# A change to a kernel

A Trainium2 kernel in raw Bass. Each change is traced through the code before it is run; then its result is given, and at the end why.

## The inputs

From the reference program:

~~~python
D_MODEL = 1024
BATCH = 1
SEQ = 128
DEPTH = 2
DEC_BATCH = 1
DEC_SEQ = 512
PAST_LEN = 128
GRID_W = 64
ML_HEADS = 4
ML_HEAD_DIM = 128
ML_WIDTH = ML_HEADS * ML_HEAD_DIM
ML_CHUNK = 64
CV_WIDTH = 512
CV_TAPS = 3
NA_HEADS = 8
NA_HEAD_DIM = 64
NA_WIDTH = NA_HEADS * NA_HEAD_DIM
NA_WIN_ROWS = 8
NA_WIN_COLS = 16
NA_QBLOCK = 16
NA_KBAND = 32
N_BRANCH = 3
N_EXPERTS = 16
EC_CAPACITY_FACTOR = 2
MOE_FF = 1024
ROPE_BASE = 10000.0
NORM_EPS = 1e-6
PROJ_SIZES = (ML_WIDTH, ML_WIDTH, ML_WIDTH, ML_WIDTH, 2 * ML_HEADS, 2 * ML_HEADS,
              CV_WIDTH, CV_WIDTH, CV_WIDTH, NA_WIDTH, NA_WIDTH, NA_WIDTH, N_BRANCH * D_MODEL)
PROJ_WIDTH = sum(PROJ_SIZES)
kernel_name = 'hybrid_mlstm_conv_natten_ec_diffusion_step'
~~~

The reference program's inputs, by name, type and shape:

~~~text
x_prompt: float32 [1, 128, 1024]
x_sample: float32 [1, 512, 1024]
c: float32 [1, 1024]
cache_ctx_k: float32 [1, 2, 128, 8, 64]
cache_ctx_v: float32 [1, 2, 128, 8, 64]
state_mlstm_c: float32 [1, 2, 2, 4, 128, 128]
state_mlstm_n: float32 [1, 2, 2, 4, 128]
state_mlstm_m: float32 [1, 2, 2, 4]
c_ctx: float32 [1024]
ada_w: float32 [2, 1024, 6144]
ada_b: float32 [2, 6144]
norm1_g: float32 [2, 1024]
norm2_g: float32 [2, 1024]
w_in: float32 [2, 1024, 8208]
b_in: float32 [2, 8208]
ml_fbias: float32 [2, 2, 4]
ml_out_g: float32 [2, 512]
cv_w: float32 [2, 3, 512]
na_q_g: float32 [2, 64]
na_k_g: float32 [2, 64]
na_rpb: float32 [2, 8, 15, 31]
w_pa: float32 [2, 512, 1024]
w_pb: float32 [2, 512, 1024]
w_pc: float32 [2, 512, 1024]
w_o: float32 [2, 1024, 1024]
w_router: float32 [2, 1024, 16]
w_gate: float32 [2, 16, 1024, 1024]
w_up: float32 [2, 16, 1024, 1024]
w_down: float32 [2, 16, 1024, 1024]
~~~

## The kernel

This version passes the check below. Parts that the changes do not touch are left out, as marked.

~~~python
import concourse.bass as bass
from concourse import mybir
# ... lines 3 to 8 stand in the diff
P = 128
D = 1024
KD = D // P
DEPTH = 2
TP, TS = 128, 512
T = TP + TS
HALF = T // 2
NTILE = T // P
# ... lines 17 to 20 left out
WB = 512
KB = WB // P
NBLK, QB, KBAND = 4, 16, 32
NE, FF = 16, 1024
CAP_P, CAP_S = 2 * TP // NE, 2 * TS // NE
CAP = CAP_S + CAP_P
NPAIR = NE // 2
# ... lines 28 to 33 left out
C_CB, C_CC, C_CH = 2064, 2576, 3088
C_NQ, C_NK, C_NV, C_GT = 3600, 4112, 4624, 5136
PROJ = C_GT + 3 * D
# ... lines 37 to 39 left out
NPRM = Q_BV + 2 * WB
B_MQ, B_MK, B_MO, B_CB, B_CC, B_CH, B_NQ, B_NK, B_GT = 0, 4, 12, 16, 20, 24, 28, 32, 40
K_ID, K_ONE, K_BLK, K_ROT, K_COS, K_SIN = 0, 128, 256, 384, 512, 1024
# ... lines 43 to 55 stand in the diff
class Signal:
    def __init__(self, sem, per_layer, unit=1):
        self.sem, self.per_layer, self.unit = sem, per_layer, unit
    def at(self, l, k):
        return self.sem, (l * self.per_layer + k) * self.unit
# ... lines 61 to 73 stand in the diff
        par = sb("par", [P, NPRM])
        rowpar = sb("rowpar", [8, 4])
        silu_c = sb("silu_c", [P, KD, 2])
        mod = sb("mod", [P, 48, 2])
        a1 = sb("a1", [P, KD, 2])
        a2 = sb("a2", [P, KD, 2])
        eps = sb("eps", [P, 1])
        acol = sb("acol", [P, 2, NTILE, 8])
        wr = sb("wr", [P, KD, NE])
        wg16 = sb("wg16", [P, KD, 16])
        gq = sb("gq", [P, 1])
        rbias = sb("rbias", [8, 1])
        wend = sb("wend", [P, 8])
# ... lines 87 to 99 stand in the diff
            return a.rearrange("p (%s) -> p %s" % (" ".join(names), " ".join(names)),
                               **{c: s for c, s in zip(names, shape)})
        ident = cst[:, K_ID:K_ID + P]
        ones = cst[:, K_ONE:K_ONE + P]
        blkones = cst[:, K_BLK:K_BLK + P]
        rotate = cst[:, K_ROT:K_ROT + P]
        cosT = cst[:, K_COS:K_COS + TS]
        sinT = cst[:, K_SIN:K_SIN + TS]
        iota = cst[:, K_IOTA:K_IOTA + CAP_S]
        def tri(d):
            return cst[:, K_TRI + d * P:K_TRI + (d + 1) * P]
        Y_TOP = ARENA - KB * T
        y_ml = view(Y_TOP, KB, T)
        y_na = view(Y_TOP - KB * T, KB, T)
        y_cv = view(Y_TOP - 2 * KB * T, KB, T)
        mq = view(0, HM, T)
        mk = view(2560, HM, T)
        mv = view(5120, NTILE, WB)
# ... lines 118 to 141 left out
        cks = view(NA_C, KB, P)
# ... lines 143 to 145 left out
        assert NA_C + 2560 <= Y_TOP - KB * T
        cc_t = view(5120, KB, T)
        u_pad = view(7680, T + 4)
        conv_t = view(8324, T)
# ... lines 150 to 181 stand in the diff
        x_sq = signal("x_sq", 2 * KD)
        x_ss = signal("x_ss", 2)
        x_root = signal("x_root", 2)
# ... lines 185 to 247 left out
        pick_ready = signal("pick_ready", NPAIR)
        gated_ready = signal("gated_ready", NPAIR)
        scat_ps = signal("scat_ps", NPAIR)
        scat_ready = signal("scat_ready", NPAIR)
        gather_ps = signal("gather_ps", 3 * NPAIR)
        xg_ready = signal("xg_ready", 3 * NPAIR)
        up_ps = signal("up_ps", 2 * NE)
        silu_ready = signal("silu_ready", 2 * NE)
# ... lines 256 to 261 stand in the diff
        pe_passed = semaphore("pe_passed")
        dve_passed = semaphore("dve_passed")
        pool_passed = semaphore("pool_passed")
# ... lines 265 to 278 left out
        U_CV = unit("cv", 3 * KB)
        U_MG = unit("mg", 2 * 3 * KD)
        U_WO = unit("dve", KD)
# ... lines 282 to 290 left out
        def bank(u):
            return 2 * (u % 4)
# ... lines 293 to 301 left out
        SEG = [(0, TP), (TP, T)]
        steps = [(g, hd, d) for g in range(2) for hd in range(HM) for d in range(2)]
        e_before = [0]
        for g, _, _ in steps:
            e_before.append(e_before[-1] + (4 if g else 1))
        def stiles(g, d):
            if g == 0:
                return [(0, 0, P)]
            if d == 0:
# ... lines 311 to 316 stand in the diff
            def load(l, q, src, i=None, j=None):
                s = (q if i is None else j) % NSLOT
                before = l * SLOT_LAYER[s] + slot_uses(q)
                if i is not None:
                    before = before + i * (PAIR_CHUNKS // NSLOT)
                sp.wait_ge(slot_used[s], before + 1)
# ... lines 323 to 350 stand in the diff
            pool.dma_start(cst[:, :], const).then_inc(start_in, 16)
            pool.dma_start(silu_c[:, :, :], cond.rearrange("(k p) c -> p k c", p=P)).then_inc(start_in, 16)
            with pool.Fori(0, DEPTH) as l:
# ... lines 354 to 361 left out
                pool.sem_inc(pool_passed, 1)
                pool.dma_start(new_m[l, 0:HM, :], rowM[0:HM, 0, TP - 1:TP]).then_inc(state_out.sem, 16)
                pool.dma_start(new_m[l, HM:8, :], rowM[HM:8, 1, 0:1]).then_inc(state_out.sem, 16)
                pool.wait_ge(*state_copied.at(l, 8))
                pool.sem_inc(pool_passed, 1)
                pool.dma_start(new_cn[l, :, :, :].rearrange("g d v -> d g v"), cout).then_inc(state_out.sem, 16)
                pool.wait_ge(*h_done.at(l, 16))
                pool.sem_inc(pool_passed, 1)
                pool.dma_start(cks[:, :, :], ckT[l, :, :].rearrange("(j p) t -> p j t", p=P)).then_inc(ctx_in.sem, 16)
                pool.dma_start(cvs, cv[l, :, :]).then_inc(ctx_in.sem, 16)
                for t in range(NTILE):
                    pool.wait_ge(*nv_staged.at(l, t + 1))
                    pool.sem_inc(pool_passed, 1)
                    if t == 0:
                        pool.wait_ge(*head_normed.at(l, 12))
                        pool.sem_inc(pool_passed, 1)
# ... lines 378 to 386 left out
                pool.sem_inc(pool_passed, 1)
# ... lines 388 to 400 left out
                for s in range(8):
# ... lines 402 to 408 left out
                    if 1 <= s <= 6:
                        pool.wait_ge(*score_max.at(l, s + 2))
                        pool.sem_inc(pool_passed, 1)
                        bias_load(s + 1)
                    if s in (3, 5):
                        pool.wait_ge(*att_ps.at(l, (s - 1) // 2 + 1))
                        pool.sem_inc(pool_passed, 1)
# ... lines 416 to 424 left out
        def _(pe):
            def chunk(l, q, n, i=None, j=None):
                s = (q if i is None else j) % NSLOT
                before = l * SLOT_LAYER[s] + slot_uses(q)
                if i is not None:
                    before = before + i * (PAIR_CHUNKS // NSLOT)
                pe.wait_ge(slot_landed[s], (before + 1) * 16)
                return s, ring[:, s, :].rearrange("p (k n) -> p k n", n=n)
# ... lines 433 to 435 left out
            def tile_unit(l, u, weights, acts, nk):
                free_unit(l, u)
                for half in range(2):
                    for k in range(nk):
                        last = pe.matmul(ps[:, bank(u) + half, 0:HALF], weights(k),
# ... lines 441 to 464 stand in the diff
                    pe.wait_ge(*emptied(l, u0 - HM + i))
                    pe.matmul(ps[:, bank(u0 + i), :], rotate, src[:, i, TP:T], start=True, stop=True)\
                        .then_inc(unit_full.sem, 1)
            def head_sums(l, u0, n0, lhs, tmp):
                for i in range(KB):
# ... lines 470 to 483 stand in the diff
                    for half in range(2):
                        last = pe.matmul(ps[:, 2 + half, 0:HALF], ones, h[:, k, half * HALF:(half + 1) * HALF],
                                         start=(k == 0), stop=(k == KD - 1))
                last.then_inc(x_ss.sem, 1)
            def mlstm(l):
                def scores(s):
# ... lines 490 to 493 left out
                    lo, hi = SEG[g]
# ... lines 495 to 498 left out
                def broadcasts(s):
                    g, hd, d = steps[s]
                    lo, hi = SEG[g]
# ... lines 502 to 508 left out
                def sums(s):
                    g, hd, d = steps[s]
                    lo, hi = SEG[g]
# ... lines 512 to 552 left out
            def attention(l):
# ... lines 554 to 572 left out
                def outputs(s):
# ... lines 574 to 576 left out
                    def turn(a):
                        r = 4 * s + a
                        pe.wait_ge(*prob_ready.at(l, r + 1))
                        if r >= 2:
                            pe.wait_ge(*probT_ready.at(l, r - 1))
                        for i in range(nt):
                            last = pe.transpose(ps[:, 4 + r % 2, i * P:(i + 1) * P],
                                                prob[:, s % 2, a, i * P:(i + 1) * P], ident)
                        last.then_inc(probT_ps.sem, 1)
# ... lines 586 to 612 left out
                for s in range(10):
                    if s == 2:
                        pe.wait_ge(*ctx_in.at(l, 2))
                    scores(s)
                    if s:
# ... lines 618 to 631 stand in the diff
                        pe.wait_ge(*yml_ready.at(l, KB))
                    if b == 1:
# ... lines 634 to 655 stand in the diff
                for t in range(NTILE):
                    for k in range(KD):
                        last = pe.matmul(ps[:, 0, t * NE:(t + 1) * NE], h[:, k, t * P:(t + 1) * P], wr[:, k, :],
                                         start=(k == 0), stop=(k == KD - 1))
                last.then_inc(logit_ps.sem, 1)
                for n in range(2 * NTILE):
# ... lines 662 to 673 left out
                pe.sem_inc(pe_passed, 1)
# ... lines 675 to 678 left out
            def experts(l, i):
                n = l * NPAIR + i
                pe.wait_ge(pick_ready.sem, n + 1)
                for dt in range(KD):
                    out = ps[:, dt // 3, (dt % 3) * 2 * CAP:(dt % 3 + 1) * 2 * CAP]\
                        .rearrange("p (e c) -> p e c", e=2)
                    for t in range(1, NTILE):
                        last = pe.matmul(out[:, :, 0:CAP_S], h_tok[:, t, dt * P:(dt + 1) * P],
                                         pick_s[:, t - 1, :, :], start=(t == 1), stop=(t == NTILE - 1))
                    last = pe.matmul(out[:, :, CAP_S:CAP], h_tok[:, 0, dt * P:(dt + 1) * P],
                                     pick_p[:, :, 0:CAP_P], start=True, stop=True)
# ... lines 690 to 692 left out
                for t in range(NTILE - 1):
                    pe.transpose(ps[:, 7, t * P:(t + 1) * P],
# ... lines 695 to 733 stand in the diff
                    q = 7 if dt % 2 == 0 else 5
                    if dt >= 2:
                        pe.wait_ge(x_added.sem, KD * n + dt - 1)
                    pe.matmul(ps[:, b, :], y_s[:, dt * P:(dt + 1) * P], scat_s, start=True, stop=True)
                    pe.matmul(ps[:, q, 0:TP], y_p[0:64, dt * P:(dt + 1) * P], scat_p[0:64, :],
                              start=True, stop=True).then_inc(spread_ps.sem, 1)
# ... lines 740 to 750 stand in the diff
                rope_rows(l, U_RQ, mq, 0)
                project(l, R_MK, U_MK)
                rope_rows(l, U_RK, mk, HM)
                project_tokens(l, R_MV, U_MV)
# ... lines 755 to 765 left out
                pe.sem_inc(pe_passed, 1)
# ... lines 767 to 782 left out
                pe.wait_ge(*emptied(l, U_NV + NTILE - 1))
# ... lines 784 to 794 left out
                pe.sem_inc(pe_passed, 1)
# ... lines 796 to 798 left out
        def _(act):
# ... lines 800 to 831 left out
            def head_roots(l, u0, tmp, scale):
                for i in range(KB):
                    empty(l, u0 + i, tmp[:, i, :], eps[:, :], ACT.Sqrt, scale)
                    act.drain()
                    act.sem_inc(root_ready.sem, 1)
            def mlstm(l):
                for s, (g, hd, d) in enumerate(steps):
# ... lines 839 to 848 left out
                    lo, hi = SEG[g]
# ... lines 850 to 893 left out
            act.wait_ge(start_in, 48)
            act.activation(silu_c[:, :, :], silu_c[:, :, :], ACT.Silu).then_inc(cond_ready, 1)
# ... lines 896 to 901 stand in the diff
                    empty(l, U_MQ + i, mq[:, i, :], bcol(B_MQ + i))
                for i in range(HM):
# ... lines 904 to 919 left out
                for u0, us, b0, dst in ((U_NQ, U_SQ, B_NQ, nq), (U_NK, U_SK, B_NK, nk)):
# ... lines 921 to 926 left out
                    if dst is nk:
                        act.wait_ge(*head_normed.at(l, HM + KB))
# ... lines 929 to 942 left out
                act.activation(aff[:, :, :], aff[:, :, :], ACT.Exp).then_inc(logit_exp.sem, 1)
                for n in range(2 * NTILE):
                    t, half = n // 2, n % 2
                    act.wait_ge(*tok_ps.at(l, n + 1))
                    act.activation(h_tok[:, t, half * 512:(half + 1) * 512], ps[:, 4 + n % 4, :], ACT.Copy)\
                        .then_inc(tok_copied.sem, 1)
                with act.Fori(0, NPAIR) as i:
                    n = l * NPAIR + i
# ... lines 951 to 964 stand in the diff
                                           ps[0:CAP_S, half, :], ACT.Copy)
                            act.activation(y_p[32 * e:32 * e + CAP_P, half * 512:(half + 1) * 512],
                                           ps[CAP_S:CAP, half, :], ACT.Copy).then_inc(down_copied.sem, 1)
                act.wait_ge(*layer_x.at(l, 1))
        @block.vector
        def _(dve):
            def root_x(l, r):
# ... lines 972 to 974 left out
                for k in range(KD):
                    dve.tensor_tensor(h[:, k, :], x[:, k, :], rstd[:, :], ALU.mult).then_inc(x_normed.sem, 1)
            def rope(l, u0, dst):
                for i in range(HM):
                    dve.wait_ge(*unit_full.at(l, u0 + i + 1))
                    dve.tensor_tensor(rope_tmp, ps[:, bank(u0 + i), :], sinT, ALU.mult).then_inc(dve_emptied.sem, 1)
                    dve.tensor_tensor(dst[:, i, TP:T], dst[:, i, TP:T], cosT, ALU.mult)
                    dve.drain()
                    dve.tensor_tensor(dst[:, i, TP:T], dst[:, i, TP:T], rope_tmp, ALU.add).then_inc(roped.sem, 1)
# ... lines 984 to 1015 left out
            def mlstm(l):
                def weights(s):
                    g, hd, d = steps[s]
                    lo, hi = SEG[g]
# ... lines 1020 to 1043 left out
                def divide(s):
                    g, hd, d = steps[s]
                    lo, hi = SEG[g]
# ... lines 1047 to 1056 left out
                    if d == 0:
                        dve.tensor_tensor(y_ml[:, hd, lo:hi], ps[:, 6, 0:n], e, ALU.mult).then_inc(h_done.sem, 1)
# ... lines 1059 to 1087 left out
            def attention(l):
                def maxima(s):
# ... lines 1090 to 1095 left out
                    for a in range(4):
                        dve.wait_ge(*score_ps.at(l, 4 * s + a + 1))
                        dve.sem_inc(dve_passed, 1)
# ... lines 1099 to 1104 left out
                def scale(s):
# ... lines 1106 to 1109 left out
                    for a in range(4):
                        dve.tensor_scalar(prob[:, s % 2, a, 0:w], prob[:, s % 2, a, 0:w], rs[:, s % 2, a:a + 1],
                                          None, ALU.mult).then_inc(prob_ready.sem, 1)
                def copy_out(nb):
                    dve.wait_ge(*att_ps.at(l, nb + 1))
                    src = ps[:, 6 + nb % 2, :].rearrange("p (j q) -> p j q", j=KB)
                    if nb == 0:
                        dve.tensor_copy(y_na[:, :, 0:TP], src).then_inc(att_copied.sem, 1)
# ... lines 1118 to 1130 left out
            def convolution(l):
# ... lines 1132 to 1135 left out
                for i in range(KB):
                    dve.wait_ge(*emptied(l, U_CV + 3 * i))
                    u = U_CV + 3 * i + 1
                    dve.wait_ge(*unit_full.at(l, u + 1))
                    dve.scalar_tensor_tensor(cols(conv_t), pair_ps(u), par[:, Q_BIN + B_CH + i:Q_BIN + B_CH + i + 1],
                                             cols(cc_t[:, i, :]), ALU.add, ALU.mult).then_inc(dve_emptied.sem, 1)
# ... lines 1142 to 1157 left out
                    dve.scalar_tensor_tensor(cols(y_cv[:, i, :]), pair_ps(u),
                                             par[:, Q_BIN + B_CB + i:Q_BIN + B_CB + i + 1], cols(conv_t),
                                             ALU.add, ALU.mult).then_inc(dve_emptied.sem, 1)
                    dve.drain()
                    dve.sem_inc(conv_done.sem, 1)
            def merge(l):
                for i in range(3 * KD):
                    dt = i % KD
                    dve.wait_ge(*emptied(l, U_MG + 2 * i))
                    dve.wait_ge(*unit_full.at(l, U_MG + 2 * i + 2))
# ... lines 1168 to 1174 left out
                    dve.sem_inc(merged_ready.sem, 1)
            def mix_in(l):
# ... lines 1177 to 1187 left out
                dve.sem_inc(x_mixed.sem, KD)
            def route(l):
# ... lines 1190 to 1200 left out
                dve.tensor_tensor(aff[:, :, :], aff[:, :, :], smax[:, :, None].to_broadcast([P, NTILE, NE]),
                                  ALU.mult).then_inc(aff_ready.sem, 1)
# ... lines 1203 to 1222 left out
                dve.tensor_scalar(pos_r[0:NE, :], pos_r[0:NE, :], -1.0, None, ALU.add).then_inc(pos_ready.sem, 1)
# ... lines 1224 to 1228 left out
            def experts(l, i):
# ... lines 1230 to 1234 left out
                pos_p = posT[:, 0, bass.ds(2 * i, 2)][:, :, None].to_broadcast(con)
                aff_p = aff[:, 0, bass.ds(2 * i, 2)][:, :, None].to_broadcast(con)
                dve.tensor_tensor(pick_s[:, :, :, :], iota[:, None, None, :].to_broadcast(lat), pos_s, ALU.is_equal)
                dve.tensor_tensor(pick_p[:, :, :], iota[:, None, 0:32].to_broadcast(con), pos_p, ALU.is_equal)\
                    .then_inc(pick_ready.sem, 1)
                dve.drain()
                dve.tensor_tensor(gated_s[:, :, :, :], pick_s[:, :, :, :], aff_s, ALU.mult)
                dve.tensor_tensor(gated_p[:, :, :], pick_p[:, :, :], aff_p, ALU.mult).then_inc(gated_ready.sem, 1)
# ... lines 1243 to 1256 stand in the diff
                    q = 7 if dt % 2 == 0 else 5
                    dve.scalar_tensor_tensor(x[:, dt, TP:T], ps[:, b, :], mod[:, 40 + dt, 1:2], x[:, dt, TP:T],
                                             ALU.mult, ALU.add)
                    dve.scalar_tensor_tensor(x[:, dt, 0:TP], ps[:, q, 0:TP], mod[:, 40 + dt, 0:1], x[:, dt, 0:TP],
                                             ALU.mult, ALU.add).then_inc(x_added.sem, 1)
# ... lines 1262 to 1264 left out
            with dve.Fori(0, DEPTH) as l:
                dve.wait_ge(*params_in.at(l, 5))
                dve.wait_ge(*mod_ps.at(l, 1))
# ... lines 1268 to 1271 left out
                for a, c, g in ((a1, 8, Q_G1), (a2, 32, Q_G2)):
                    dve.scalar_tensor_tensor(a[:, :, :], mod[:, c:c + 8, :], 1.0,
                                             par[:, g:g + 8][:, :, None].to_broadcast([P, 8, 2]),
                                             ALU.add, ALU.mult).then_inc(scale_ready.sem, 1)
# ... lines 1276 to 1290 left out
                for t in range(NTILE):
# ... lines 1292 to 1296 left out
                    dve.sem_inc(nv_staged.sem, 1)
# ... lines 1298 to 1300 left out
                dve.sem_inc(bias_zeroed.sem, 1)
# ... lines 1302 to 1309 left out
                dve.sem_inc(layer_x.sem, 1)
# ... lines 1311 to 1316 left out
    half = 32
# ... lines 1318 to 1382 left out
        aps.append(nc.dram_tensor(n, v.shape, mybir.dt.from_np(v.dtype), kind="ExternalInput").ap())
    outs = {"yT": (D, T), "new_k": (DEPTH, WB, TP), "new_v": (DEPTH, TP, WB), "new_cn": (DEPTH, 8, P, P + 1), "new_m": (DEPTH, 8, 1)}
    for n, s in outs.items():
        aps.append(nc.dram_tensor(n, s, mybir.dt.float32, kind="ExternalOutput").ap())
# ... lines 1387 to 1396 left out
~~~

## The check

Each version is built for the chip and then run in the instruction-level simulator with its race detector on. The run must end, and the outputs must be finite and agree with the reference within bounds. A version can fail by a data race, a semaphore race, a deadlock, NaN or inf, wrong values, a read of memory that it has not written, or a refusal by the build. The simulator fills memory that was never written with NaN and refuses most reads of bytes that still belong to an earlier tile.

## Change 1, to the kernel above

~~~diff
--- before.py
+++ after.py
@@ -3,6 +3,7 @@
 from contextlib import ExitStack
 import numpy as np
 F32 = mybir.dt.float32
+F32R = mybir.dt.float32r
 ALU = mybir.AluOpType
 ACT = mybir.ActivationFunctionType
 AX = mybir.AxisListType
@@ -43,13 +44,17 @@
 K_TRI, K_MASK, K_IOTA = 1536, 1792, 1920
 NCONST = 1984
 NSLOT = 4
-ADA_CHUNKS = 6 * D // 512
-(R_MQ, R_MK, R_MV, R_MO, R_NQ, R_NK, R_NV, R_CC, R_CH, R_CB) = range(ADA_CHUNKS, ADA_CHUNKS + 10)
-R_MERGE = R_CB + 1
-R_O = R_MERGE + 9
-R_END = R_O + 2
+CHUNK = 2048
+CC = CHUNK // KD
+ADA_CHUNKS = 6 * D // CC
+(R_MQ, R_MK, R_MV, R_MO, R_NQ, R_NK, R_NV) = range(ADA_CHUNKS, ADA_CHUNKS + 14, 2)
+R_CONV = R_NV + 2
+R_MERGE = R_CONV + 6
+R_O = R_MERGE + 18
+R_END = R_O + 4
 R_EXP = -(-R_END // NSLOT) * NSLOT
-PAIR_CHUNKS = 12
+EXP_CHUNKS = 12
+PAIR_CHUNKS = 2 * EXP_CHUNKS
 def slot_uses(q):
     return sum(1 for c in range(q % NSLOT, q, NSLOT) if c < R_END or c >= R_EXP)
 SLOT_LAYER = [slot_uses(R_EXP + NPAIR * PAIR_CHUNKS + s) for s in range(NSLOT)]
@@ -61,13 +66,18 @@
 def step_program(nc, xT, cond, const, prm, rowp, biasT, ckT, cv, c0, ada_w, w_in, w_pa, w_pb, w_pc,
                  w_o, w_router, w_gate, w_up, w_down, yT, new_k, new_v, new_cn, new_m, nv_dram):
     with ExitStack() as ctx:
-        def sb(name, shape):
-            return ctx.enter_context(nc.sbuf_tensor(name, shape, F32))
+        def sb(name, shape, dtype=F32):
+            return ctx.enter_context(nc.sbuf_tensor(name, shape, dtype))
         def signal(name, per_layer, unit=1):
             return Signal(ctx.enter_context(nc.semaphore(name)), per_layer, unit)
         def semaphore(name):
             return ctx.enter_context(nc.semaphore(name))
-        ring = sb("ring", [P, NSLOT, 4096])
+        ring = sb("ring", [P, NSLOT, CHUNK])
+        y_s = sb("y_s", [P, D])
+        y_p = sb("y_p", [P, D])
+        act_row = sb("act_row", [CAP, 2, 512])
+        w_hi = sb("w_hi", [P, 2, CHUNK], F32R)
+        w_lo = sb("w_lo", [P, 2, CHUNK], F32R)
         x = sb("x", [P, KD, T])
         h = sb("h", [P, KD, T])
         cst = sb("cst", [P, NCONST])
@@ -87,13 +97,22 @@
         mx = sb("mx", [P, 2, 4])
         rs = sb("rs", [P, 2, 4])
         rstd = sb("rstd", [P, T])
-        ARENA = 21760
-        arena = sb("arena", [P, ARENA])
+        mod_row = sb("mod_row", [2, 2, 2 * CC])
+        ARENA = 21248
+        arena_space = ExitStack()
+        arena = arena_space.enter_context(nc.sbuf_tensor("arena", [P, ARENA], F32))
+        arena_space.close()
+        arena_ff = sb("arena_ff", [P, 11008])
+        xg_hi = sb("xg_hi", [P, KD, 2, CAP], F32R)
+        xg_lo = sb("xg_lo", [P, KD, 2, CAP], F32R)
+        act_hi = sb("act_hi", [P, 2, KD, CAP], F32R)
+        act_lo = sb("act_lo", [P, 2, KD, CAP], F32R)
+        ctx.enter_context(nc.sbuf_tensor("arena_rest", [P, ARENA - 11008 - 4 * 2 * KD * CAP], F32))
         ps = ctx.enter_context(nc.psum_tensor("ps", [P, 8, 512], F32))
-        def view(at, *shape):
+        def view(at, *shape, store=arena, size=ARENA):
             n = int(np.prod(shape))
-            assert at + n <= ARENA
-            a = arena[:, at:at + n]
+            assert at + n <= size
+            a = store[:, at:at + n]
             if len(shape) == 1:
                 return a
             names = "abcd"[:len(shape)]
@@ -150,32 +169,32 @@
         merged = view(0, KD, T)
         gate_t = view(9728, 2, T)
         prod_t = view(11008, T)
-        h_tok = view(0, NTILE, D)
-        aff = view(5120, NTILE, NE)
-        posT = view(5200, NTILE, NE)
-        smax = view(5280, NTILE)
-        affT = view(5312, T)
-        work = view(5952, T)
-        mask_r = view(6592, T)
-        pos_r = view(7232, T)
-        top8 = view(7872, 8)
-        pick_s = view(7936, NTILE - 1, 2, CAP_S)
-        pick_p = view(8448, 2, 32)
-        gated_s = view(8512, NTILE - 1, 2, CAP_S)
-        gated_p = view(9024, 2, 32)
-        scat_s = view(9088, TS)
-        scat_p = view(9600, TP)
-        xg = view(9728, KD, 2, CAP)
-        act_t = view(11008, 2, KD, CAP)
-        silu_t = view(12288, 2, 4, CAP)
-        y_s = view(12928, D)
-        y_p = view(13952, D)
+        def ff(at, *shape):
+            return view(at, *shape, store=arena_ff, size=11008)
+        h_tok = ff(0, NTILE, D)
+        aff = ff(5120, NTILE, NE)
+        posT = ff(5200, NTILE, NE)
+        smax = ff(5280, NTILE)
+        affT = ff(5312, T)
+        work = ff(5952, T)
+        mask_r = ff(6592, T)
+        pos_r = ff(7232, T)
+        top8 = ff(7872, 8)
+        pick_s = ff(7936, NTILE - 1, 2, CAP_S)
+        pick_p = ff(8448, 2, 32)
+        gated_s = ff(8512, NTILE - 1, 2, CAP_S)
+        gated_p = ff(9024, 2, 32)
+        scat_s = ff(9088, TS)
+        scat_p = ff(9600, TP)
+        silu_t = ff(9728, 512)
         slot_landed = [semaphore(f"slot{s}_landed") for s in range(NSLOT)]
         slot_used = [semaphore(f"slot{s}_used") for s in range(NSLOT)]
         start_in = semaphore("start_in")
         cond_ready = semaphore("cond_ready")
         consts_set = semaphore("consts_set")
         params_in = signal("params_in", 5, 16)
+        mod_row_ps = signal("mod_row_ps", ADA_CHUNKS // 2)
+        mod_row_copied = signal("mod_row_copied", ADA_CHUNKS // 2)
         mod_ps = signal("mod_ps", 1)
         mod_ready = signal("mod_ready", 1)
         scale_ready = signal("scale_ready", 2)
@@ -256,6 +275,12 @@
         act_ready = signal("act_ready", 2 * NE)
         down_ps = signal("down_ps", 2 * NE)
         down_copied = signal("down_copied", 2 * NE)
+        actT_ps = signal("actT_ps", 2 * NE)
+        actT_hi = signal("actT_hi", 2 * NE)
+        actT_ready = signal("actT_ready", 2 * NE)
+        xg_hi_ready = signal("xg_hi_ready", 3 * NPAIR)
+        hi_ready = semaphore("hi_ready")
+        half_used = [semaphore(f"split{b}_used") for b in range(2)]
         spread_ps = signal("spread_ps", KD * NPAIR)
         x_added = signal("x_added", KD * NPAIR)
         stored = semaphore("stored")
@@ -311,6 +336,8 @@
                 return [(i, i * P, TS) for i in range(4)]
             return [(i, 0, (i + 1) * P) for i in (3, 2, 1, 0)]
         asteps = [(None, 0), (None, 1)] + [(n, g) for n in range(NBLK) for g in range(2)]
+        expert_chunks = [(w, kh, nh) for nh in range(2) for w in (w_gate, w_up) for kh in range(2)] + \
+                        [(w_down, kh, nh) for kh in range(2) for nh in range(2)]
         block = ctx.enter_context(nc.Block())
         @block.sync
         def _(sp):
@@ -323,28 +350,33 @@
                 n = src.shape[2]
                 dst = ring[:, s, :].rearrange("p (k n) -> p k n", n=n)
                 sp.dma_start(dst, src).then_inc(slot_landed[s], 16)
-            def rows_of(w, c, n=512):
+            def rows_of(w, c, n=CC):
                 return w.rearrange("(k p) n -> p k n", p=P)[:, :, c:c + n]
             with sp.Fori(0, DEPTH) as l:
                 ada_l = ada_w[l, :, :]
                 win_l = w_in[l, :, :]
                 for q in range(ADA_CHUNKS):
-                    load(l, q, rows_of(ada_l, 512 * q))
+                    load(l, q, rows_of(ada_l, CC * q))
                 for q, c in ((R_MQ, C_MQ), (R_MK, C_MK), (R_MV, C_MV), (R_MO, C_MO), (R_NQ, C_NQ),
-                             (R_NK, C_NK), (R_NV, C_NV), (R_CC, C_CC), (R_CH, C_CH), (R_CB, C_CB)):
-                    load(l, q, rows_of(win_l, c))
+                             (R_NK, C_NK), (R_NV, C_NV)):
+                    for j in range(2):
+                        load(l, q + j, rows_of(win_l, c + CC * j))
+                for j in range(2):
+                    for b, c in enumerate((C_CC, C_CH, C_CB)):
+                        load(l, R_CONV + 3 * j + b, rows_of(win_l, c + CC * j))
                 for b, w in enumerate((w_pa, w_pb, w_pc)):
-                    load(l, R_MERGE + 3 * b, rows_of(w[l, :, :], 0, D))
                     for j in range(2):
-                        load(l, R_MERGE + 3 * b + 1 + j, rows_of(win_l, C_GT + b * D + 512 * j))
-                for j in range(2):
-                    load(l, R_O + j, rows_of(w_o[l, :, :], 512 * j))
+                        load(l, R_MERGE + 6 * b + j, rows_of(w[l, :, :], 512 * j, 512))
+                    for j in range(4):
+                        load(l, R_MERGE + 6 * b + 2 + j, rows_of(win_l, C_GT + b * D + CC * j))
+                for j in range(4):
+                    load(l, R_O + j, rows_of(w_o[l, :, :], CC * j))
                 with sp.Fori(0, NPAIR) as i:
                     for e in range(2):
-                        for j, (w, half) in enumerate(((w_gate, 0), (w_up, 0), (w_gate, 1), (w_up, 1),
-                                                       (w_down, 0), (w_down, 1))):
-                            load(l, R_EXP + 6 * e + j, rows_of(w[l, 2 * i + e, :, :], 512 * half),
-                                 i, 6 * e + j)
+                        for j, (w, kh, nh) in enumerate(expert_chunks):
+                            load(l, R_EXP + EXP_CHUNKS * e + j,
+                                 rows_of(w[l, 2 * i + e, 512 * kh:512 * (kh + 1), :], 512 * nh, 512),
+                                 i, EXP_CHUNKS * e + j)
         @block.gpsimd
         def _(pool):
             pool.dma_start(x[:, :, :], xT.rearrange("(k p) t -> p k t", p=P)).then_inc(start_in, 16)
@@ -441,24 +473,27 @@
                                          acts(k)[:, half * HALF:(half + 1) * HALF],
                                          start=(k == 0), stop=(k == nk - 1))
                 return last.then_inc(unit_full.sem, 1)
-            def project(l, q, u0, stride=1):
-                s, w = chunk(l, q, 512)
-                for f in range(4):
-                    last = tile_unit(l, u0 + stride * f, lambda k: w[:, k, f * P:(f + 1) * P],
-                                     lambda k: h[:, k, :], KD)
-                release(s)
+            def project(l, q, u0):
+                for j in range(2):
+                    s, w = chunk(l, q + j, CC)
+                    for f in range(2):
+                        last = tile_unit(l, u0 + 2 * j + f, lambda k: w[:, k, f * P:(f + 1) * P],
+                                         lambda k: h[:, k, :], KD)
+                    release(s)
             def release(s):
                 pe.drain()
                 pe.sem_inc(slot_used[s], 1)
             def project_tokens(l, q, u0):
-                s, w = chunk(l, q, 512)
+                two = [chunk(l, q + j, CC) for j in range(2)]
                 for t in range(NTILE):
                     free_unit(l, u0 + t)
-                    for k in range(KD):
-                        last = pe.matmul(ps[:, bank(u0 + t), :], h[:, k, t * P:(t + 1) * P], w[:, k, :],
-                                         start=(k == 0), stop=(k == KD - 1))
+                    for j, (s, w) in enumerate(two):
+                        for k in range(KD):
+                            last = pe.matmul(ps[:, bank(u0 + t), j * CC:(j + 1) * CC], h[:, k, t * P:(t + 1) * P],
+                                             w[:, k, :], start=(k == 0), stop=(k == KD - 1))
                     last.then_inc(unit_full.sem, 1)
-                release(s)
+                for s, _ in two:
+                    release(s)
             def rope_rows(l, u0, src, first):
                 for i in range(HM):
                     free_unit(l, u0 + i)
@@ -470,14 +505,28 @@
                     pe.wait_ge(*sq_ready.at(l, n0 + i + 1))
                     tile_unit(l, u0 + i, lambda k: lhs, lambda k: tmp[:, i, :], 1)
             def modulation(l):
+                def turn(r):
+                    pe.wait_ge(*mod_row_copied.at(l, r + 1))
+                    pe.sem_inc(pe_passed, 1)
+                    for f in range(4):
+                        last = pe.transpose(ps[:, 0, 2 * (4 * r + f):2 * (4 * r + f) + 2],
+                                            mod_row[:, r % 2, f * P:(f + 1) * P], ident[0:2, 0:2])
+                    return last
                 for q in range(ADA_CHUNKS):
-                    s, w = chunk(l, q, 512)
-                    for f in range(4):
-                        for k in range(KD):
-                            last = pe.matmul(ps[:, 0, 2 * (4 * q + f):2 * (4 * q + f) + 2],
-                                             w[:, k, f * P:(f + 1) * P], silu_c[:, k, :],
-                                             start=(k == 0), stop=(k == KD - 1))
+                    s, w = chunk(l, q, CC)
+                    r = q // 2
+                    if q % 2 == 0 and r >= 2:
+                        pe.wait_ge(*mod_row_copied.at(l, r - 1))
+                    for k in range(KD):
+                        last = pe.matmul(ps[0:2, 4 + r % 2, (q % 2) * CC:(q % 2 + 1) * CC], silu_c[:, k, :],
+                                         w[:, k, :], start=(k == 0), stop=(k == KD - 1))
                     last.then_inc(slot_used[s], 1)
+                    if q % 2:
+                        pe.drain()
+                        pe.sem_inc(mod_row_ps.sem, 1)
+                        if r:
+                            turn(r - 1)
+                turn(ADA_CHUNKS // 2 - 1).then_inc(mod_ps.sem, 1)
             def x_sums(l, r):
                 for k in range(KD):
                     pe.wait_ge(*x_sq.at(l, r * KD + k + 1))
@@ -618,14 +667,15 @@
                         outputs(s - 1)
                 outputs(9)
             def convolution(l):
-                slots = [chunk(l, q, 512) for q in (R_CC, R_CH, R_CB)]
-                for f in range(KB):
-                    for j, (s, w) in enumerate(slots):
-                        tile_unit(l, U_CV + 3 * f + j, lambda k: w[:, k, f * P:(f + 1) * P],
-                                  lambda k: h[:, k, :], KD)
-                pe.drain()
-                for s, _ in slots:
-                    pe.sem_inc(slot_used[s], 1)
+                for j in range(2):
+                    slots = [chunk(l, R_CONV + 3 * j + b, CC) for b in range(3)]
+                    for f in range(2):
+                        for b, (s, w) in enumerate(slots):
+                            tile_unit(l, U_CV + 3 * (2 * j + f) + b, lambda k: w[:, k, f * P:(f + 1) * P],
+                                      lambda k: h[:, k, :], KD)
+                    pe.drain()
+                    for s, _ in slots:
+                        pe.sem_inc(slot_used[s], 1)
             def merge(l):
                 for b, y in enumerate((y_ml, y_cv, y_na)):
                     if b == 0:
@@ -634,22 +684,24 @@
                         pe.wait_ge(*conv_done.at(l, KB))
                     if b == 2:
                         pe.wait_ge(*att_copied.at(l, 5))
-                    sp_, wp = chunk(l, R_MERGE + 3 * b, D)
-                    for j in range(2):
-                        sg, wgt = chunk(l, R_MERGE + 3 * b + 1 + j, 512)
-                        for f in range(4):
-                            dt = 4 * j + f
+                    wp = [chunk(l, R_MERGE + 6 * b + j, 512) for j in range(2)]
+                    for j in range(4):
+                        sg, wgt = chunk(l, R_MERGE + 6 * b + 2 + j, CC)
+                        for f in range(2):
+                            dt = 2 * j + f
                             u = U_MG + 2 * (b * KD + dt)
                             tile_unit(l, u, lambda k: wgt[:, k, f * P:(f + 1) * P], lambda k: h[:, k, :], KD)
-                            tile_unit(l, u + 1, lambda k: wp[:, k, dt * P:(dt + 1) * P], lambda k: y[:, k, :], KB)
+                            tile_unit(l, u + 1, lambda k: wp[dt // 4][1][:, k, dt % 4 * P:(dt % 4 + 1) * P],
+                                      lambda k: y[:, k, :], KB)
                         release(sg)
-                    release(sp_)
+                    for s, _ in wp:
+                        release(s)
             def mix_out(l):
                 pe.wait_ge(*merged_ready.at(l, 24))
-                for j in range(2):
-                    s, w = chunk(l, R_O + j, 512)
-                    for f in range(4):
-                        tile_unit(l, U_WO + 4 * j + f, lambda k: w[:, k, f * P:(f + 1) * P],
+                for j in range(4):
+                    s, w = chunk(l, R_O + j, CC)
+                    for f in range(2):
+                        tile_unit(l, U_WO + 2 * j + f, lambda k: w[:, k, f * P:(f + 1) * P],
                                   lambda k: merged[:, k, :], KD)
                     release(s)
             def route(l):
@@ -695,39 +747,51 @@
                                  gated_s[:, t, :, :].rearrange("p e c -> p (e c)"), ident)
                 pe.transpose(ps[0:64, 3, 0:TP], gated_p[:, :, :].rearrange("p e c -> p (e c)"), ident)\
                     .then_inc(scat_ps.sem, 1)
+                pe.wait_ge(xg_ready.sem, 3 * n + 3)
+                pe.wait_ge(scat_ready.sem, n + 1)
                 for e in range(2):
                     m = n * 2 + e
-                    for half in range(2):
-                        c = 6 * e + 2 * half
-                        sg, wg = chunk(l, R_EXP + c, 512, i, c)
-                        su, wu = chunk(l, R_EXP + c + 1, 512, i, c + 1)
-                        if half == 0 and e == 0:
-                            pe.wait_ge(xg_ready.sem, 3 * n + 3)
-                            pe.wait_ge(scat_ready.sem, n + 1)
-                        if half == 0 and e == 1:
-                            pe.wait_ge(act_ready.sem, 2 * m - 1)
-                        if half == 1 and e == 1:
-                            pe.wait_ge(act_ready.sem, 2 * m)
-                        for b, w, s in ((3 + 2 * half, wg, sg), (4 + 2 * half, wu, su)):
-                            for f in range(4):
-                                for k in range(KD):
-                                    last = pe.matmul(ps[:, b, f * CAP:(f + 1) * CAP], w[:, k, f * P:(f + 1) * P],
-                                                     xg[:, k, e, :], start=(k == 0), stop=(k == KD - 1))
-                            last.then_inc(slot_used[s], 1)
-                        pe.drain()
-                        pe.sem_inc(up_ps.sem, 1)
-                    for half in range(2):
-                        c = 6 * e + 4 + half
-                        s, w = chunk(l, R_EXP + c, 512, i, c)
-                        pe.wait_ge(act_ready.sem, 2 * m + 1 + 1)
-                        if e == 1:
-                            pe.wait_ge(down_copied.sem, 2 * m - 1 + half)
-                        for f in range(KD):
-                            last = pe.matmul(ps[0:CAP, half, :], act_t[:, e, f, :], w[:, f, :],
-                                             start=(f == 0), stop=(f == KD - 1))
-                        last.then_inc(slot_used[s], 1)
-                        pe.drain()
-                        pe.sem_inc(down_ps.sem, 1)
+                    def turn_act(half):
+                        pe.wait_ge(act_ready.sem, 2 * m + half + 1)
+                        for f in range(4):
+                            last = pe.transpose(ps[:, 7, f * CAP:(f + 1) * CAP],
+                                                act_row[0:CAP, half, f * P:(f + 1) * P], ident[0:CAP, 0:CAP])
+                        last.then_inc(actT_ps.sem, 1)
+                    for c, (w, kh, nh) in enumerate(expert_chunks):
+                        q = EXP_CHUNKS * e + c
+                        s = q % NSLOT
+                        pe.wait_ge(slot_used[s], l * SLOT_LAYER[s] + slot_uses(R_EXP + q) + 1
+                                   + i * (PAIR_CHUNKS // NSLOT) + 1)
+                        hi = w_hi[:, q % 2, :].rearrange("p (k n) -> p k n", k=4)
+                        lo = w_lo[:, q % 2, :].rearrange("p (k n) -> p k n", k=4)
+                        if c == 8:
+                            pe.wait_ge(actT_ready.sem, 2 * m + 1)
+                        if c == 10:
+                            pe.wait_ge(actT_ready.sem, 2 * m + 2)
+                        if e == 1 and c in (8, 9):
+                            pe.wait_ge(down_copied.sem, 2 * m - 1 + nh)
+                        if c < 8:
+                            b = 3 + 2 * nh + (w is w_up)
+                            a_hi, a_lo = xg_hi[:, :, e, :], xg_lo[:, :, e, :]
+                        else:
+                            b = nh
+                            a_hi, a_lo = act_hi[:, e, :, :], act_lo[:, e, :, :]
+                        for k in range(4):
+                            kk = 4 * kh + k
+                            for part, (a, ww) in enumerate(((a_hi, hi), (a_hi, lo), (a_lo, hi))):
+                                last = pe.matmul(ps[0:CAP, b, :], a[:, kk, :], ww[:, k, :],
+                                                 start=(kk == 0 and part == 0), stop=(kk == KD - 1 and part == 2))
+                        last.then_inc(half_used[q % 2], 1)
+                        if c in (3, 7):
+                            pe.drain()
+                            pe.sem_inc(up_ps.sem, 1)
+                        if c in (10, 11):
+                            pe.drain()
+                            pe.sem_inc(down_ps.sem, 1)
+                        if c == 5:
+                            turn_act(0)
+                        if c == 8:
+                            turn_act(1)
                 pe.wait_ge(down_copied.sem, 4 * n + 4)
                 for dt in range(KD):
                     b = 2 if dt % 2 == 0 else 6
@@ -740,11 +804,11 @@
                 pe.wait_ge(x_added.sem, KD * n + KD)
             for s in range(NSLOT):
                 pe.sem_inc(slot_used[s], 1)
+            for b in range(2):
+                pe.sem_inc(half_used[b], 1)
             pe.wait_ge(cond_ready, 1)
             with pe.Fori(0, DEPTH) as l:
                 modulation(l)
-                pe.drain()
-                pe.sem_inc(mod_ps.sem, 1)
                 x_sums(l, 0)
                 pe.wait_ge(*h_ready.at(l, KD))
                 project(l, R_MQ, U_MQ)
@@ -896,6 +960,10 @@
             act.wait_ge(consts_set, 1)
             with act.Fori(0, DEPTH) as l:
                 act.wait_ge(*params_in.at(l, 5))
+                for r in range(ADA_CHUNKS // 2):
+                    act.wait_ge(*mod_row_ps.at(l, r + 1))
+                    act.activation(mod_row[:, r % 2, :], ps[0:2, 4 + r % 2, :], ACT.Copy)\
+                        .then_inc(mod_row_copied.sem, 1)
                 square_x(l, 0)
                 norm_x(l, 0)
                 for i in range(HM):
@@ -951,14 +1019,27 @@
                     for j in range(3):
                         act.wait_ge(gather_ps.sem, 3 * n + j + 1)
                         w = 3 if j < 2 else 2
-                        act.activation(xg[:, 3 * j:3 * j + w, :, :].rearrange("p a e c -> p (a e c)"),
-                                       ps[:, j, 0:w * 2 * CAP], ACT.Copy).then_inc(xg_ready.sem, 1)
+                        act.activation(xg_hi[:, 3 * j:3 * j + w, :, :].rearrange("p a e c -> p (a e c)"),
+                                       ps[:, j, 0:w * 2 * CAP], ACT.Copy).then_inc(xg_hi_ready.sem, 1)
                     for e in range(2):
                         m = 2 * n + e
-                        for half in range(2):
-                            act.wait_ge(up_ps.sem, 2 * m + half + 1)
-                            act.activation(silu_t[:, half, :, :].rearrange("p f c -> p (f c)"),
-                                           ps[:, 3 + 2 * half, 0:4 * CAP], ACT.Silu).then_inc(silu_ready.sem, 1)
+                        for c in range(EXP_CHUNKS):
+                            q = EXP_CHUNKS * e + c
+                            s = q % NSLOT
+                            act.wait_ge(slot_landed[s], (l * SLOT_LAYER[s] + slot_uses(R_EXP + q)
+                                                         + i * (PAIR_CHUNKS // NSLOT) + 1) * 16)
+                            act.wait_ge(half_used[q % 2], n * (PAIR_CHUNKS // 2) + q // 2 + 1)
+                            act.activation(w_hi[:, q % 2, :], ring[:, s, :], ACT.Copy).then_inc(hi_ready, 1)
+                            if c in (5, 9):
+                                half = (c - 5) // 4
+                                act.wait_ge(up_ps.sem, 2 * m + half + 1)
+                                act.activation(silu_t[0:CAP, :], ps[0:CAP, 3 + 2 * half, :], ACT.Silu)\
+                                    .then_inc(silu_ready.sem, 1)
+                            if c in (7, 10):
+                                half = (c - 7) // 3
+                                act.wait_ge(actT_ps.sem, 2 * m + half + 1)
+                                act.activation(act_hi[:, e, 4 * half:4 * half + 4, :].rearrange("p f c -> p (f c)"),
+                                               ps[:, 7, 0:4 * CAP], ACT.Copy).then_inc(actT_hi.sem, 1)
                         for half in range(2):
                             act.wait_ge(down_ps.sem, 2 * m + half + 1)
                             act.activation(y_s[64 * e:64 * e + CAP_S, half * 512:(half + 1) * 512],
@@ -1243,14 +1324,34 @@
                 dve.wait_ge(scat_ps.sem, n + 1)
                 dve.tensor_copy(scat_s, ps[:, 7, :])
                 dve.tensor_copy(scat_p[0:64, :], ps[0:64, 3, 0:TP]).then_inc(scat_ready.sem, 1)
+                for j in range(3):
+                    w = 3 if j < 2 else 2
+                    at = slice(3 * j, 3 * j + w)
+                    dve.wait_ge(xg_hi_ready.sem, 3 * n + j + 1)
+                    dve.tensor_tensor(xg_lo[:, at, :, :].rearrange("p a e c -> p (a e c)"),
+                                      ps[:, j, 0:w * 2 * CAP],
+                                      xg_hi[:, at, :, :].rearrange("p a e c -> p (a e c)").bitcast(F32),
+                                      ALU.subtract).then_inc(xg_ready.sem, 1)
                 for e in range(2):
                     m = 2 * n + e
-                    for half in range(2):
-                        dve.wait_ge(silu_ready.sem, 2 * m + half + 1)
-                        dve.tensor_tensor(act_t[:, e, 4 * half:4 * half + 4, :].rearrange("p f c -> p (f c)"),
-                                          ps[:, 4 + 2 * half, 0:4 * CAP],
-                                          silu_t[:, half, :, :].rearrange("p f c -> p (f c)"), ALU.mult)\
-                            .then_inc(act_ready.sem, 1)
+                    for c in range(EXP_CHUNKS):
+                        q = EXP_CHUNKS * e + c
+                        dve.wait_ge(hi_ready, n * PAIR_CHUNKS + q + 1)
+                        dve.tensor_tensor(w_lo[:, q % 2, :], ring[:, q % NSLOT, :], w_hi[:, q % 2, :].bitcast(F32),
+                                          ALU.subtract).then_inc(slot_used[q % NSLOT], 1)
+                        if c in (5, 9):
+                            half = (c - 5) // 4
+                            dve.wait_ge(silu_ready.sem, 2 * m + half + 1)
+                            dve.tensor_tensor(act_row[:, half, :], ps[0:CAP, 4 + 2 * half, :], silu_t[0:CAP, :],
+                                              ALU.mult).then_inc(act_ready.sem, 1)
+                        if c in (7, 10):
+                            half = (c - 7) // 3
+                            dve.wait_ge(actT_hi.sem, 2 * m + half + 1)
+                            at = slice(4 * half, 4 * half + 4)
+                            dve.tensor_tensor(act_lo[:, e, at, :].rearrange("p f c -> p (f c)"),
+                                              ps[:, 7, 0:4 * CAP],
+                                              act_hi[:, e, at, :].rearrange("p f c -> p (f c)").bitcast(F32),
+                                              ALU.subtract).then_inc(actT_ready.sem, 1)
                 for dt in range(KD):
                     dve.wait_ge(spread_ps.sem, KD * n + dt + 1)
                     b = 2 if dt % 2 == 0 else 6
~~~

### Trace

1. The diff in its order.
   - Constants: F32R, CHUNK=2048, CC=256, ring chunk numbering, EXP_CHUNKS=12, PAIR_CHUNKS=24.
   - SBUF: `ring` shrinks; `y_s`, `y_p`, `act_row`, `w_hi`, `w_lo` and `mod_row` are new. The arena drops to 21248 words, is closed, and its range is given to `arena_ff`, `xg_hi/lo`, `act_hi/lo` and `arena_rest`.
   - Views: the router and expert buffers move to `ff`.
   - Semaphores: `mod_row_*`, `actT_*`, `xg_hi_ready`, `hi_ready`, `half_used`.
   - SP: loads in 2048-word chunks.
   - PE: projections over two chunks, row-form modulation (banks 4, 5, 0), convolution, merge, mix_out, and experts with a three-part product (banks 3 to 6, 0, 1, 7).
   - ACT: modulation row copies and the hi parts. DVE: the lo parts and the release of expert slots.

2. Ring numbering. ADA_CHUNKS = 6144/256 = 24. R_MQ=24 up to R_NV=36, R_CONV=38, R_MERGE=44, R_O=62, R_END=66, R_EXP=68. Numbers 66 and 67 are skipped. SLOT_LAYER is 65, 65, 64, 64. Each pair adds 24/4 = 6 uses per slot, matching `i * (PAIR_CHUNKS // NSLOT)`. The merge holds two `wp` slots while four gate chunks pass: chunks 44 and 45 take slots 0 and 1, and 46 and 47 take slots 2 and 3. Chunk 48 then needs slot 0, which `wp[0]` still holds. Does that hang?

3. The merge loop for b=0 runs j=0..3, with `sg, wgt = chunk(l, R_MERGE + 6 * b + 2 + j, CC)`. j=0 is chunk 46 (slot 2), j=1 is chunk 47 (slot 3), j=2 is chunk 48 (slot 0).
   - SP loads 48 only after `sp.wait_ge(slot_used[0], before + 1)`, that is, after chunk 44 is released.
   - PE releases chunk 44 only in `for s, _ in wp: release(s)`, after the j loop.
   - At j=2 PE waits on `slot_landed[0]` for chunk 48.
   - SP therefore waits for the release of 44 while PE waits for 48 to land. No other printed line increments `slot_used[0]` here: the DVE increments belong to the experts. `slot_used` starts at 1 from PE's initial increment, so the count before loading 48 is short by exactly one. The cycle closes.

4. Could the value already be high? `slot_uses(48)` counts 0, 4, ..., 44 = 12 uses, so SP needs `slot_used[0]` at 13: the initial 1 plus 12 releases. Chunks 0 to 40 are 11 uses, giving 12. Only chunk 44's release gives 13. The wait is never met in layer 0, on any schedule.

5. Modulation. Rows r use bank 4 + r%2; `mod_row_copied` at r-1 guards reuse at r>=2. `turn(r-1)` runs after row r, writing bank 0 columns 8(r-1) to 8r-1. Bank 0 is not a row bank, and the `mod_row` half is rewritten only after `mod_row_ps` of r+2, later in PE order than `turn(r)`. ACT and PE advance together for r = 0, 1 and 11.

6. Convolution: chunks 38, 39, 40 sit in slots 2, 3, 0, then 41, 42, 43 in 1, 2, 3. The first three are released before the second three are all needed, and 41 has free slot 1. `project_tokens` holds two slots and needs no third. These do not hang.

7. Expert handshakes. ACT chunk q waits `half_used[q % 2]` at 12n + q//2 + 1. With the initial 1 that is every earlier use of that half. `hi_ready` then orders DVE's `w_lo`, and PE waits for DVE's slot increment. At c=5 ACT needs `up_ps` from PE's c=3; PE's `turn_act(0)` needs DVE's c=5 product. At c=9 ACT needs PE's c=7, and PE's c=8 turn needs DVE's c=9, whose half was freed by c=7. At c=10 ACT waits for that turn. No cycle appears.

8. Expert banks: gate and up are 3/4 and 5/6, down 0/1, turned activations 7. PE waits `xg_ready` and `scat_ready` before touching 0, 1, 3 or 7, and `actT_ready` before rewriting 7. The e=1 down groups wait `down_copied` at 4n+1 and 4n+2. The reads by ACT and DVE of banks 0 to 2 for the hi and lo parts are chained by `xg_hi_ready`, and those of the turned activations in bank 7 by `actT_hi`. Orders hold.

9. `y_p` is now a fresh tensor. ACT writes rows 0..15 and 32..47, while PE reads `y_p[0:64, ...]`. Rows 16..31 and 48..63 have no printed writer. The lines left out could hold a memset; it stays a possible fault, and the merge comes before it.

10. Space, in bytes per partition: ring 32768, y_s and y_p 8192, act_row 4096, w_hi and w_lo 32768, x and h 40960, cst 7936, arena range 84992, mod_row 4096, rstd 2560. The sum is 218368, before `par` (over 4096) and the small tensors. The Trainium skill's SBUF page gives 224 KiB active (229376) and about 208 KiB (212992) usable once the SWDGE descriptor scratch is reserved. The sum exceeds the second figure by at least 5376 and not the first. The reserve's actual size is set, if anywhere, in lines left out, so a refusal by the build is possible but rests on that size.

11. Weighing. Three faults are found. The merge cycle follows wholly from printed lines and the slot arithmetic, whatever the timing. The space refusal would be met earlier, if the usual scratch is reserved; the arena was trimmed by 2048 bytes, which suggests a fit to some limit that the printed lines do not give. The `y_p` rows would be met only after the merge. The forecast is that PE and SP wait on each other for ever at chunk 48 of layer 0, with a build refusal as the main alternative.

Verdict before the run: it deadlocks (chance of passing: 3 in 100).

### Result

The version was refused by the build.

~~~text
AssertionError: ran out of SBUF while allocating tensor arena (dt.float32[128, 21248]); need 84992B, have 72544B (base=156800, top=229344)
  line 1489, in kernel: step_program(nc, *aps)
  line 103, in step_program: arena = arena_space.enter_context(nc.sbuf_tensor("arena", [P, ARENA], F32))
~~~

## Trying a fix

The message gives base=156800 and top=229344, so 72544B remain, while `arena` needs 21248 words, or 84992B. It is 12448B short. The change moved `y_s` and `y_p` out of the arena and added `act_row`, `w_hi`, `w_lo` and `mod_row` in front of it, yet left 20480B of the arena range as unused `arena_rest`. A repair must reuse at least 12448B. `w_lo` (16384B) and `y_p` (4096B) fill that range exactly; both live only after the merge. `y_p` becomes an arena view again. Steps 3 and 4 also hold: chunk 48 needs the slot of chunk 44. Releasing `wp[0]` early would leave chunk 49 behind chunk 45, so each `wp` half is loaded just before its two gate chunks.

~~~diff
--- before.py
+++ after.py
@@ -75,8 +75,6 @@
         ring = sb("ring", [P, NSLOT, CHUNK])
         y_s = sb("y_s", [P, D])
-        y_p = sb("y_p", [P, D])
         act_row = sb("act_row", [CAP, 2, 512])
         w_hi = sb("w_hi", [P, 2, CHUNK], F32R)
-        w_lo = sb("w_lo", [P, 2, CHUNK], F32R)
         x = sb("x", [P, KD, T])
         h = sb("h", [P, KD, T])
@@ -108,5 +106,6 @@
         act_hi = sb("act_hi", [P, 2, KD, CAP], F32R)
         act_lo = sb("act_lo", [P, 2, KD, CAP], F32R)
-        ctx.enter_context(nc.sbuf_tensor("arena_rest", [P, ARENA - 11008 - 4 * 2 * KD * CAP], F32))
+        w_lo = sb("w_lo", [P, 2, CHUNK], F32R)
+        ctx.enter_context(nc.sbuf_tensor("arena_rest", [P, ARENA - 11008 - 4 * 2 * KD * CAP - 2 * CHUNK], F32))
         ps = ctx.enter_context(nc.psum_tensor("ps", [P, 8, 512], F32))
         def view(at, *shape, store=arena, size=ARENA):
@@ -188,4 +187,5 @@
         scat_p = ff(9600, TP)
         silu_t = ff(9728, 512)
+        y_p = view(ARENA - D, D)
         slot_landed = [semaphore(f"slot{s}_landed") for s in range(NSLOT)]
         slot_used = [semaphore(f"slot{s}_used") for s in range(NSLOT)]
@@ -367,7 +367,8 @@
                 for b, w in enumerate((w_pa, w_pb, w_pc)):
                     for j in range(2):
-                        load(l, R_MERGE + 6 * b + j, rows_of(w[l, :, :], 512 * j, 512))
-                    for j in range(4):
-                        load(l, R_MERGE + 6 * b + 2 + j, rows_of(win_l, C_GT + b * D + CC * j))
+                        load(l, R_MERGE + 6 * b + 3 * j, rows_of(w[l, :, :], 512 * j, 512))
+                        for c in range(2):
+                            load(l, R_MERGE + 6 * b + 3 * j + 1 + c,
+                                 rows_of(win_l, C_GT + b * D + CC * (2 * j + c)))
                 for j in range(4):
                     load(l, R_O + j, rows_of(w_o[l, :, :], CC * j))
@@ -685,16 +686,16 @@
                     if b == 2:
                         pe.wait_ge(*att_copied.at(l, 5))
-                    wp = [chunk(l, R_MERGE + 6 * b + j, 512) for j in range(2)]
-                    for j in range(4):
-                        sg, wgt = chunk(l, R_MERGE + 6 * b + 2 + j, CC)
-                        for f in range(2):
-                            dt = 2 * j + f
-                            u = U_MG + 2 * (b * KD + dt)
-                            tile_unit(l, u, lambda k: wgt[:, k, f * P:(f + 1) * P], lambda k: h[:, k, :], KD)
-                            tile_unit(l, u + 1, lambda k: wp[dt // 4][1][:, k, dt % 4 * P:(dt % 4 + 1) * P],
-                                      lambda k: y[:, k, :], KB)
-                        release(sg)
-                    for s, _ in wp:
-                        release(s)
+                    for j in range(2):
+                        sp_, wp = chunk(l, R_MERGE + 6 * b + 3 * j, 512)
+                        for c in range(2):
+                            sg, wgt = chunk(l, R_MERGE + 6 * b + 3 * j + 1 + c, CC)
+                            for f in range(2):
+                                dt = 4 * j + 2 * c + f
+                                u = U_MG + 2 * (b * KD + dt)
+                                tile_unit(l, u, lambda k: wgt[:, k, f * P:(f + 1) * P], lambda k: h[:, k, :], KD)
+                                tile_unit(l, u + 1, lambda k: wp[:, k, dt % 4 * P:(dt % 4 + 1) * P],
+                                          lambda k: y[:, k, :], KB)
+                            release(sg)
+                        release(sp_)
             def mix_out(l):
                 pe.wait_ge(*merged_ready.at(l, 24))
~~~

The base falls by 20480B to 136320; with 84992B the arena ends at 221312, below 229344. In the merge, chunk 48 takes slot 0 after chunk 44 is released, and no held slot is needed by a later chunk of its own group. The new risk is `w_lo` and `y_p` lying over `y_na` and `y_ml`, whose merge reads end before the experts. Faults in the float32r products or in left-out lines may remain, but a pass is the likelier outcome. Chance of passing: 77 in 100.

The patched version was refused by the build.

~~~text
AssertionError: 
  line 1490, in kernel: step_program(nc, *aps)
  line 164, in step_program: assert NA_C + 2560 <= Y_TOP - KB * T
~~~

### A second try, on top of the first

The first fault is gone: the arena is now allocated. The first patch fell short only in keeping the smaller ARENA, whose second fault the refusal had hidden. The message is the bare assertion `NA_C + 2560 <= Y_TOP - KB * T`. With ARENA at 21248, `Y_TOP` is 21248 - 4 * 640 = 18688 and the right side 16128. With the earlier 21760 they were 19200 and 16640, and the same assertion held. `NA_C` is defined in a left-out line that the change does not touch, so it likely lies above 13568 and at most at 14080: the context keys would run into `y_na`. The line at fault is `ARENA = 21248`. The repair gives the 512 words back.

~~~diff
--- before.py
+++ after.py
@@ -97,5 +97,5 @@
         rstd = sb("rstd", [P, T])
         mod_row = sb("mod_row", [2, 2, 2 * CC])
-        ARENA = 21248
+        ARENA = 21760
         arena_space = ExitStack()
         arena = arena_space.enter_context(nc.sbuf_tensor("arena", [P, ARENA], F32))
~~~

The arena now takes 87040B from base 136320 and ends at 223360, below 229344. The assertion compares the numbers of the passing kernel again. `arena_rest` grows to 1536 words; `w_lo` covers words 16128 to 20224 and `y_p` 20736 to 21760, inside `y_ml`, so they do not overlap. The merge order is still unproved by a run, and the split float32r products or left-out lines may hide another fault. Chance of passing: 77 in 100.

The patched version passed the check.

The pass confirms that the arena fits, that the assertion holds at 21760 words and that the merge ends; no run tested the merge hunks alone, nor was the patched version run on a chip. It cures the fault, giving up the 2048 B trim and `y_p` as its own tensor. The 12448 B are the shortfall at 21248 words only; the 87040 B of the arena that passed need 14496 B saved, by reuse or otherwise. "the context keys would run into `y_na`" is false: `cks` takes 512 words. The range for `NA_C` is inferred about a left-out line.

## Why change 1 failed

A tensor from `nc.sbuf_tensor` must fit whole between base and top when it is allocated; closing `arena_space` afterwards helps only later tensors. Net growth before the end was 14336 B: `y_s`, `y_p`, `act_row` and `mod_row` at 4096 B each, less 2048 B of trim. The earlier kernel therefore ended 1888 B below the top.

The second rule is that views placed down from the end of the arena move with `ARENA`, while the views counted up from 0 stay. The earlier size kept the views at `NA_C` and `y_na` apart, as the assertion asks.

The third is that a ring slot may be held across later loads only if its release does not wait for a load into that slot, or for a load issued behind that one.

On a chip. The build refuses this version, so no program exists and nothing reaches a chip.

The trace in hindsight. Step 10 went wrong in its weighing, and step 11 in its ranking. Step 10's sum of 218368 B is right and lies 5376 B above the 212992 B that the Trainium skill's SBUF page calls usable. It was nevertheless left as "possible", and a deadlock, which needs a built program, was ranked above it. Step 11 read the trim of `ARENA` as a sign of a fit without netting it against the additions.

The message's top is 229344, not 212992. The reserve is likely inside the base: the base exceeds the trace's tensors by 23424 B, and `par` and the small tensors likely account for well under half of that.

No step tested the trim against the printed assertion on `NA_C`, which refused the second build.

The merge cycle of steps 3 and 4 recounts correctly (value 12, wait for 13) but was not run. The patched version lacks it.

Step 8 is inexact: the gathers and transposes write banks 0, 1, 3 and 7 before the quoted waits. Step 9's read of `y_p[0:64, ...]` remains in the patched version, where `y_p` lies over `y_ml`.

To carry over. When a change moves buffers out of a nearly full shared SBUF region into tensors of their own, net the added bytes per partition, counting a two-row tensor at full width, against the space left. When it also trims that region, recheck every view and assertion placed from its end. Rank a likely build refusal ahead of any run-time hang.
